# A change to a kernel

A Trainium2 kernel in Tile. Each change is traced through the code before it is run; then its result is given, and at the end why.

## The inputs

From the reference program:

~~~python
D_MODEL = 1024
BATCH = 1
SEQ = 1024
DEPTH = 1
DEC_BATCH = 1
DEC_SEQ = 1024
PAST_LEN = 128
D_MIX = D_MODEL
MLA_HEADS = 4
NOPE_DIM = 128
ROPE_DIM = 64
V_DIM = 128
QK_DIM = NOPE_DIM + ROPE_DIM
Q_LORA = 256
KV_LORA = 128
ROPE_THETA = 10000.0
Q_BLOCK = 128
MLA_WIDTH = MLA_HEADS * V_DIM
FOURIER_WIDTH = D_MIX - MLA_WIDTH
F_GROUPS = 8
F_GROUP_DIM = FOURIER_WIDTH // F_GROUPS
D_IN = Q_LORA + KV_LORA + ROPE_DIM + FOURIER_WIDTH
D_FF = int(math.ceil(8 * D_MODEL / 3 / 256) * 256)
N_MOD = 6
EPS = 1e-6
kernel_name = "hybrid_mla_fnet_adaln_encoder"
_drawn_inputs = setup_inputs
def setup_inputs(seed: int = 0) -> dict:
    key = jax.random.key(seed)
    ks = jax.random.split(key, 24)
    f32 = jnp.float32
    def nrm(k, shape, fan_in, mult=1.0):
        return jax.random.normal(k, shape, f32) * (mult * fan_in ** -0.5)
    def gain(k, shape):
        return 1.0 + 0.05 * jax.random.normal(k, shape, f32)
    return {
        "x_prompt": jax.random.normal(ks[0], (BATCH, SEQ, D_MODEL), f32),
        "x_sample": jax.random.normal(ks[1], (DEC_BATCH, DEC_SEQ, D_MODEL), f32),
        "c_prompt": jax.random.normal(ks[2], (BATCH, D_MODEL), f32),
        "c_sample": jax.random.normal(ks[3], (DEC_BATCH, D_MODEL), f32),
        "w_ada": nrm(ks[4], (DEPTH, D_MODEL, N_MOD * D_MODEL), D_MODEL, 0.5),
        "b_ada": 0.02 * jax.random.normal(ks[5], (DEPTH, N_MOD * D_MODEL), f32),
        "g_mix": gain(ks[6], (DEPTH, D_MODEL)),
        "w_in": nrm(ks[7], (DEPTH, D_MODEL, D_IN), D_MODEL),
        "g_q_lat": gain(ks[8], (DEPTH, Q_LORA)),
        "w_uq": nrm(ks[9], (DEPTH, Q_LORA, MLA_HEADS * QK_DIM), Q_LORA),
        "g_kv_lat": gain(ks[10], (DEPTH, KV_LORA)),
        "w_ukv": nrm(ks[11], (DEPTH, KV_LORA, MLA_HEADS * (NOPE_DIM + V_DIM)), KV_LORA),
        "w_four": nrm(ks[12], (DEPTH, F_GROUPS, F_GROUP_DIM, F_GROUP_DIM), F_GROUP_DIM),
        "w_out": nrm(ks[13], (DEPTH, D_MIX, D_MODEL), D_MIX),
        "g_ffn": gain(ks[14], (DEPTH, D_MODEL)),
        "w_gate": nrm(ks[15], (DEPTH, D_MODEL, D_FF), D_MODEL),
        "w_up": nrm(ks[16], (DEPTH, D_MODEL, D_FF), D_MODEL),
        "w_down": nrm(ks[17], (DEPTH, D_FF, D_MODEL), D_FF),
        "g_final": gain(ks[18], (D_MODEL,)),
    }
def setup_inputs(seed=0):
    import zlib
    import numpy as np
    out = dict(_drawn_inputs(seed))
    spreads = {}
    factors = {'b_ada': 2.799,
     'g_mix': 6.41,
     'g_q_lat': 8.0,
     'w_uq': 3.144,
     'g_kv_lat': 8.0,
     'g_ffn': 3.898}
    for name, (base, spread) in spreads.items():
        noise = np.random.default_rng([zlib.crc32(name.encode()), seed]).standard_normal(out[name].shape)
        drawn = base * np.exp(spread * noise) if base else spread * noise
        out[name] = __import__('jax').numpy.asarray(drawn.astype(out[name].dtype))
    for name, factor in factors.items():
        out[name] = (out[name] * factor).astype(out[name].dtype)
    return out
~~~

## The kernel

This version passes the check below. Parts that the changes do not touch are left out, as marked.

~~~python
import functools
import math
from contextlib import ExitStack
import numpy as np
import concourse.bass as bass
import concourse.tile as tile
from concourse import mybir
from concourse.masks import make_identity
from concourse._compat import with_exitstack
F32 = mybir.dt.float32
F32R = mybir.dt.float32r
BF16 = mybir.dt.bfloat16
# ... lines 13 to 17 left out
P = 128
D = 1024
N = 1024
NC = D // P
HEADS = 4
# ... lines 23 to 33 left out
NF = FF // P
# ... lines 35 to 47 left out
def hybrid_encoder_kernel(ctx: ExitStack, tc: tile.TileContext, a: dict):
    nc = tc.nc
    here = {}
    def rd(t):
        return t.bitcast(F32)
    def split(hi, lo, src, eng=None):
        here["a"] = nc.scalar.copy(hi, src).ins
        here["v"] = (eng or nc.vector).tensor_tensor(out=lo, in0=src, in1=rd(hi), op=ALU.subtract).ins
    def first(early, late):
        tc.add_manual_dep(late, early.name, mybir.DependencyInfo(mybir.DependencyClass.NoSync, mybir.DependencyReason.DATA),
                          reason="order")
    def behind():
        st = ExitStack()
        st.enter_context(tc.issue_after(here["a"]))
        st.enter_context(tc.issue_after(here["v"]))
        return st
    def mm3(out, lh, ll, rh, rl, first, last, cont=False):
        nc.tensor.matmul(out, lh, rh, start=first, stop=False, skip_group_check=cont)
        nc.tensor.matmul(out, lh, rl, start=False, stop=False, skip_group_check=cont)
        here["t"] = here["pe"] = nc.tensor.matmul(out, ll, rh, start=False, stop=last, skip_group_check=cont).ins
    const = ctx.enter_context(tc.tile_pool(name="const", bufs=1))
# ... lines 69 to 79 left out
    def rstd(ms, n, rest=None):
# ... lines 81 to 108 left out
    s2 = [const.tile([P, NC], F32, name=f"s2_{s}") for s in range(2)]
# ... lines 110 to 127 left out
    def sub(out, x, y, eng):
        return eng.tensor_tensor(out=out, in0=x, in1=y, op=ALU.subtract).ins
    def add(out, x, y, eng):
        eng.tensor_tensor(out=out, in0=x, in1=y, op=ALU.add)
# ... lines 132 to 153 left out
    zp = zpool.enter_context(tc.tile_pool(name="zp", bufs=1, side="right", reuse_waits="tile"))
# ... lines 155 to 161 left out
    w3 = P2.enter_context(tc.tile_pool(name="p1c", bufs=1, side="right", reuse_waits="tile"))
    with ExitStack() as st:
        p1b = st.enter_context(ExitStack())
        w2 = p1b.enter_context(tc.tile_pool(name="p1b", bufs=1, side="right", reuse_waits="tile"))
        w = st.enter_context(tc.tile_pool(name="p1", bufs=1, reuse_waits="tile"))
        pp = st.enter_context(tc.tile_pool(name="p1_ps", bufs=8, space=PSUM, reuse_waits="tile"))
# ... lines 168 to 172 left out
            return w.tile([P, 512], F32, tag="sk", name=name, bufs=3)
# ... lines 174 to 194 left out
        for tag, n, bufs in (("lq", 1024, 2), ("lq", 1024, 2), ("hl0", 2048, 1), ("gah1", 512, 1), ("hh1", 2048, 1),
                             ("eoh0", 1024, 1), ("eol0", 1024, 1), ("hl1", 2048, 1), ("gah0", 512, 1), ("sk", 512, 3),
                             ("sk", 512, 3), ("sk", 512, 3), ("eoh1", 1024, 1), ("eol1", 1024, 1), ("junk", 512, 1)):
# ... lines 198 to 216 left out
        def cols_load(g, i, *ts):
            n = 4 // len(ts)
            src = a["wada1"][g, i].rearrange("p (c n) -> p c n", n=512)
# ... lines 220 to 317 left out
                ga = [w.tile([P, 512], F32, tag=f"gah{s}", name="gah") for s in range(2)]
# ... lines 319 to 485 left out
        def z_finish(k, pz):
            mz = tiny.tile([P, 4], F32, name="mz")
            if k < 2 or k == nk - 1:
                sk = [stile("lat") for _ in range(2)]
            else:
                if k == 2:
                    st1["lat"] = w3.tile([P, 4, 512], F32, tag="hf", name="lat4", bufs=1)
                sk = [st1["lat"][:, 2 * (k % 2) + u, :] for u in range(2)]
# ... lines 494 to 543 left out
        def latents(k, u):
            s, j = pairs[k]
            ti = 4 * u + j
            sk = st1.pop(("sk", k, u))
# ... lines 548 to 576 left out
        def f_finish(k, i, pc):
# ... lines 578 to 589 left out
            if i == 0 and j == 1 and s == 1:
                po = bank()
# ... lines 592 to 652 left out
        wt.append([cols_load(0, i, wada_tile()) for i in range(2)])
# ... lines 654 to 660 left out
        wt.append([cols_load(2, i, wada_tile()) for i in range(2)])
# ... lines 662 to 790 left out
        wr = P2.enter_context(tc.tile_pool(name="praw", bufs=1, side="right", reuse_waits="tile"))
# ... lines 792 to 808 left out
        def zcos_split(s, eng=None):
# ... lines 810 to 826 left out
        def wm_half(s, g, h, pool, raw=None):
# ... lines 828 to 832 left out
            raw = wm_loads(s, g, h) if raw is None else raw
            for c in range(2):
                if h == 0:
                    split(wm[0][:, c, :], wm[1][:, c, :], raw[c])
                else:
                    nc.scalar.activation(wm[0][:, c, :], raw[c], AF.Copy, scale=cmask[:, 6:7])
                    nc.vector.scalar_tensor_tensor(out=wm[1][:, c, :], in0=raw[c], scalar=cmask[:, 6:7],
                                                   in1=rd(wm[0][:, c, :]), op0=ALU.mult, op1=ALU.subtract)
# ... lines 841 to 844 left out
        split(zxs[0], zxs[1], zx)
        z0 = zcos_split(0)
        for c in range(2):
            split(tb[0][0][:, c, :], tb[0][1][:, c, :], raws[0, c])
        st1["tables"] = here["v"], nc.scalar.copy(tcor, cor[:, :NTE]).ins
# ... lines 850 to 858 left out
        with behind():
            nyq_split()
        def first_mod():
            part = bank()
            mod2(part, scT, (0, 1), early2, 0, 1)
            mp = stile("modrow")
            nc.scalar.copy(mp, part)
# ... lines 866 to 868 left out
    S = {}
    def add_x(i):
        s, b, g = i // 8, i // 2 % 4, i % 2
        bs = slice(256 * b, 256 * b + 256)
        gs = slice(512 * g, 512 * g + 512)
        pc = tiny.tile([P, 1], F32, name="pc")
        place = nc.gpsimd.tensor_tensor(out=pc, in0=S["rr"], in1=S["rr"], op=ALU.add).ins
# ... lines 876 to 882 stand in the diff
        for i in range(2):
            nc.sync.dma_start(rd(lat[i]), lat_d[s][:, :, i, 2:4, :])
        for i in range(2):
            nc.sync.dma_start(rd(ckv[:, 4 * i : 4 * i + 4]), ckv_d[s][:, 4 * i : 4 * i + 4])
        S[s] = (lat, ckv)
    def load_q(s, b):
        ql = [e.tile([P, 2, 2, P], F32R, tag=f"ql{i}", name=f"ql{i}", bufs=2) for i in range(2)]
        for i in range(2):
            nc.sync.dma_start(rd(ql[i]), lat_d[s][:, 2 * b : 2 * b + 2, i, 0:2, :])
        S["q", s, b] = ql
    def rope_q(s, b, u, bankf):
        ql = S["q", s, b]
        ti = 2 * b + u
        us = slice(u * P, u * P + P)
        pq = bankf()
        for c in range(2):
            mm3(pq[:, :256], ql[0][:, u, c, :], ql[1][:, u, c, :], wq_h[:, c, 512:], wq_l[:, c, 512:], c == 0, c == 1)
        pv = pq[:, :256].rearrange("p (h r) -> p h r", h=HEADS)
        t1 = half("qt1").rearrange("p (k h r) -> p k h r", k=2, h=HEADS)
        cb = rc[:, ti : ti + 1, :].broadcast_to([P, HEADS, ROPE])
        sb = rs[:, ti : ti + 1, :].broadcast_to([P, HEADS, ROPE])
# ... lines 904 to 907 left out
        sk = e.tile([P, HEADS, P], F32R, tag="sk", name="qsk", bufs=2)
        nc.scalar.copy(sk[:, :, :64], t1[:, 0])
        nc.vector.tensor_tensor(out=sk[:, :, 64:], in0=t1[:, 0], in1=rd(sk[:, :, :64]), op=ALU.subtract)
        S["sk", s, b, u] = sk
    def rope_flip(s, b, u, bankf):
        sk = S.pop(("sk", s, b, u))
# ... lines 914 to 920 stand in the diff
        ql = S["q", s, b]
        pq = bankf()
        hs = slice(h * P, h * P + P)
# ... lines 924 to 934 stand in the diff
        ckv = e.tile([P, 8, 2, KVL], F32R, tag="ckv", name="ckv", bufs=1)
        ql = [e.tile([P, 2, 2, P], F32R, tag=f"ql{i}", name=f"ql{i}", bufs=2) for i in range(2)]
        rc = e.tile([P, 8, ROPE], F32, tag="rc", name="rc")
        rs = e.tile([P, 8, ROPE], F32, tag="rs", name="rs")
        S[0], S["q", 0, 0] = (lat, ckv), ql
        for i in range(2):
            last = nc.sync.dma_start(rd(ql[i]), lat_d[0][:, 0:2, i, 0:2, :]).ins
# ... lines 942 to 948 left out
        S["ld2"] = [(rd(lat[i]), lat_d[0][:, :, i, 2:4, :]) for i in range(2)]
        S["ld2"] += [(rd(ckv[:, i : i + 4]), ckv_d[0][:, i : i + 4]) for i in (0, 4)]
        return rc, rs
    E0 = ExitStack()
    e0 = E0.enter_context(tc.tile_pool(name="p3q", bufs=1, side="left", reuse_waits="tile"))
    wq_h = e0.tile([P, 2, 768], F32R, name="wq_h")
    wq_l = e0.tile([P, 2, 768], F32R, name="wq_l")
    with ExitStack() as st:
        early = st.enter_context(ExitStack())
        wa = early.enter_context(tc.tile_pool(name="p2a", bufs=1, reuse_waits="tile"))
        w = st.enter_context(tc.tile_pool(name="p2", bufs=1, side="right", reuse_waits="tile"))
        pp = st.enter_context(tc.tile_pool(name="p2_ps", bufs=1, space=PSUM, reuse_waits="tile"))
# ... lines 961 to 967 left out
        for tag, n, bufs in (("wm010", 2, 1), ("wm110", 2, 1), ("wn1", 1, 1), ("wn0", 1, 1), ("wm001", 2, 1), ("wnh", 1, 1),
                             ("B0", 2, 1), ("B1", 2, 1), ("A0", 2, 1), ("A1", 2, 1), ("wm101", 2, 1)):
# ... lines 970 to 979 left out
        def zsplit(s, zcos=None):
            zsin = [wa.tile([P, 4, NZS], F32R, tag=f"zs{i}", name=f"zsin{i}", bufs=1) for i in range(2)]
            if zcos is None:
                zcos = zcos_split(s)
            with behind() if s == 0 else ExitStack():
                for c in range(0, 4, 2):
                    split(zsin[0][:, c : c + 2], zsin[1][:, c : c + 2], zs[s][:, c : c + 2, :])
            zh[s] = (zcos, zsin)
        def dft(s):
            z = zh.pop(s)
            A = [w.tile([P, 2, 512], F32R, tag=f"A{i}", name=f"A{i}", bufs=1) for i in range(2)]
# ... lines 991 to 995 left out
            for q in (0, 2, 1) if s == 0 else (0, 1):
# ... lines 997 to 1000 left out
                pe, po = bank2("d" if q == 0 else "b"), bank2()
# ... lines 1002 to 1052 left out
        def prep_wm(s, gs, ready=None):
# ... lines 1054 to 1102 left out
        def load2(c, eng=nc.sync):
# ... lines 1104 to 1113 left out
        for s in range(2):
            for t in range(8):
                with tc.issue_after(S["ld"]) if s == 1 and t == 2 else ExitStack():
                    fourier_out(s, abn, (1, 2, 3, 0)[t % 4], t // 4)
                if s == 1 and t == 1:
# ... lines 1119 to 1122 left out
                    e = E3.enter_context(tc.tile_pool(name="p3e", bufs=1, side="left", reuse_waits="tile"))
                    rc, rs = stage3_loads()
                if s == 1 and 0 < t < 5:
                    with tc.issue_after(here["st"]):
                        nc.sync.dma_start(*S["ld2"].pop(0))
# ... lines 1128 to 1144 left out
                if s == 0:
                    with tc.issue_after(here["st"]):
                        if t == 0:
                            nc.sync.dma_start(rd(wq_l), wq_d)
# ... lines 1149 to 1154 left out
                    if t == 5:
                        ps2 = bank2("d")
                        mod2(ps2, scT, (2, 3), chunks, 2, 7)
                        with tc.issue_after(here["st"]):
# ... lines 1159 to 1163 left out
                    if t in (5, 7):
                        c = t // 2 - 2
                        with tc.issue_after(here["ea"]), tc.issue_after(here["ed"]):
                            split(wq_h[:, c, :], wq_l[:, c, :], rd(wq_l[:, c, :]))
# ... lines 1168 to 1175 left out
                wmr = prep_loads(1, 1)
                wn1 = prep_wn(1, 1, wmr[0])
    P2.close()
    zpool.close()
# ... lines 1180 to 1186 stand in the diff
        return tl_ps.tile([P, 4, P], dt, tag="t", name=name, bufs=2)
    def out_load(s, b, u):
        r0 = (2 * b + u) * P
# ... lines 1190 to 1203 stand in the diff
        (nc.gpsimd if (s, b) == (1, 2) else nc.sync).dma_start(x2_d[s][r0 : r0 + P, :], x2)
        ms = tiny.tile([P, 2], F32, name="ms2")
        xn = pool.tile([P, D], F32, tag="xn", name="xn", bufs=1)
        sq = nc.scalar.activation(xn, x2, AF.Square, scale=1.0 / 32.0, accum_out=ms[:, 0:1]).ins
        r = rstd(ms[:, 0:1], 1)
        here["n"] = sq, nc.vector.tensor_scalar(out=xn, in0=x2, scalar1=r[:, 0:1], scalar2=None, op0=ALU.mult).ins
        S["xn", s, b, u] = xn
    def flip_h(s, b, u):
        r0 = (2 * b + u) * P
        xn = S.pop(("xn", s, b, u))
        for g in range(2):
            ht = tl.tile([P, 4, P], F32, tag="ht", name="ht", bufs=2)
            pt = tbank("pht")
            for c in range(4):
                nc.tensor.transpose(pt[:, c, :], xn[:, (4 * g + c) * P : (4 * g + c + 1) * P], ident)
            for c in range(4):
                cc = 4 * g + c
                nc.scalar.activation(ht[:, c, :], pt[:, c, :], AF.Identity,
                                     bias=sh2[s][:, cc : cc + 1], scale=s2[s][:, cc : cc + 1])
            nc.sync.dma_start(h2_d[s][:, 4 * g : 4 * g + 4, r0 : r0 + P], ht)
    def out_step(s, b, i):
# ... lines 1225 to 1236 stand in the diff
        st.enter_context(E0)
        st.enter_context(E3)
        def scores(s, b, h, u):
            lat = S[s][0]
            qa, qp = S["qa", s, b, h], S["qp", s, b, u]
            us = slice(u * P, u * P + P)
            ps = pp.tile([P, N], F32, tag="s", name="ps_s", bufs=2)
            for g in range(2):
                gs = slice(4 * g, 4 * g + 4)
                o = ps[:, 512 * g : 512 * g + 512].rearrange("p (t q) -> p t q", t=4)
                nc.tensor.matmul(o, qa[0][:, us], lat[0][:, gs, 0, :], start=True, stop=False)
                nc.tensor.matmul(o, qa[0][:, us], lat[1][:, gs, 0, :], start=False, stop=False)
                nc.tensor.matmul(o, qa[1][:, us], lat[0][:, gs, 0, :], start=False, stop=False)
                nc.tensor.matmul(o, qp[:, h, :], lat[0][:, gs, 1, :], start=False, stop=False)
                nc.tensor.matmul(o, qp[:, h, :], lat[1][:, gs, 1, :], start=False, stop=True)
            mx = tiny.tile([P, 1], F32, name="mx")
            nb = tiny.tile([P, 1], F32, name="nb")
            sm = tiny.tile([P, 1], F32, name="sm")
            rr = tiny.tile([P, 1], F32, name="rr")
            nc.vector.tensor_reduce(out=mx, in_=ps, axis=AX.X, op=ALU.max)
# ... lines 1257 to 1263 stand in the diff
            S["p", s, b, h, u] = p
            S["rr"] = rr
        def flip_p(s, b, h, u):
            p = S.pop(("p", s, b, h, u))
# ... lines 1268 to 1271 left out
            for g in range(2):
                pt = tbank("ppt")
                for c in range(4):
                    nc.tensor.transpose(pt[:, c, :], p[:, (4 * g + c) * P : (4 * g + c + 1) * P], ident)
                split(pth[:, 4 * g : 4 * g + 4, i, :], ptl[:, 4 * g : 4 * g + 4, i, :], pt)
# ... lines 1277 to 1289 stand in the diff
            S["ga"] = e.tile([P, 512], F32, tag="gah", name="gah")
            nc.sync.dma_start(S["ga"], ga_d[32 * g + s, :].partition_broadcast(P))
        def comb_h(s, c):
            A = e.tile([P, 4, 512], F32, tag="lat00", name="hca")
# ... lines 1294 to 1296 left out
            a11, a21, a12, a22 = (A[:, i, :] for i in range(4))
            with tc.issue_after(here["p"]):
                add(B[:, 0, :], a21, a22, nc.gpsimd)
                sub(B[:, 1, :], B[:, 0, :], a11, nc.gpsimd)
                sub(B[:, 2, :], a11, a21, nc.gpsimd)
                sub(B[:, 3, :], a12, B[:, 1, :], nc.gpsimd)
                nc.gpsimd.dma_start(hc_d[s][:, c], B)
        def wv_load(s, g):
            gs = slice(512 * g, 512 * g + 512)
            raw4 = (w if s == 0 else e).tile([P, 4, 512], F32, tag=f"lat{1 - s}{g}", name="wvr4")
            for h in range(HEADS):
                raw = raw4[:, h, :]
                nc.sync.dma_start(raw, wo_d[:, h, gs])
                S["wv", h, g] = raw
        def wv_gate(i):
# ... lines 1312 to 1322 stand in the diff
                todo[0].append(lambda: gate_half(0, 0))
            todo[0].append(lambda g=g: wv_load(0, g))
# ... lines 1325 to 1338 stand in the diff
            todo[k].append(lambda i=i: add_x(i))
        for u in range(2):
            todo[60 + u].append(lambda u=u: out_load(1, 2, u))
# ... lines 1342 to 1353 stand in the diff
                scores(s, b, h, u)
                nxt = items[k + 8 - k % 8] if k + 8 - k % 8 < nit else None
                i = k % 8
                if nxt is not None:
# ... lines 1358 to 1365 left out
                if u == 1 and k + 1 < nit:
                    absorb_q(*items[k + 1][:3], gbank)
            if 0 <= k - 2 < nit and (k - 2) % 4 == 3:
                s, b, h, u = items[k - 2]
                values(s, b, h // 2)
                if k == nit + 1:
                    S["tail", 4], S["tail", 7] = here["v"], here["a"]
            if 0 <= k - 1 < nit:
                flip_p(*items[k - 1])
                if k == nit:
# ... lines 1376 to 1385 stand in the diff
    with ExitStack() as st:
        w = st.enter_context(tc.tile_pool(name="p5", bufs=1, reuse_waits="tile"))
        HK = (0, 5, 1, 6, 4, 3, 2)
# ... lines 1389 to 1399 stand in the diff
                k = HK[i]
                src = h2_d[s][:, HSRC[k][0] : HSRC[k][0] + 4, 512 * HSRC[k][1] : 512 * HSRC[k][1] + 512] \
                    if isinstance(HSRC[k], tuple) else hc_d[s][:, :, HSRC[k], :]
                if HSTAGE[s][i] is None:
                    raw[k] = [val() for _ in range(4)]
                    for c in range(4):
                        nc.sync.dma_start(raw[k][c], src[:, c, :])
                elif HSTAGE[s][i] == "X0":
                    raw[k] = [slot(c, "hx") for c in range(2)]
                    for c in range(2):
                        nc.sync.dma_start(raw[k][c], src[:, 2 * c : 2 * c + 2, :])
                else:
                    t = quad(HSTAGE[s][i])
                    for c in (0, 2):
                        nc.sync.dma_start(t[:, c : c + 2, :], src[:, c : c + 2, :])
# ... lines 1415 to 1417 left out
            for i in range(ahead):
# ... lines 1419 to 1421 left out
                if s == 0 and i == 0:
                    S["rgu"] = [slot(j, "rgu0") for j in range(2)]
# ... lines 1424 to 1428 left out
            for i, k in enumerate(HK):
                H[k] = [quad(f"H{k}{j}", F32R) for j in range(2)]
                for c in range(0, 4, n):
                    if HSTAGE[s][i] is None:
                        for cc in range(c, c + n):
                            with behind():
                                split(H[k][0][:, cc, :], H[k][1][:, cc, :], raw[k][cc])
                    else:
                        rk = raw[k][c // 2] if HSTAGE[s][i] == "X0" else raw[k][:, c : c + n, :]
                        with behind() if s == 1 else ExitStack():
                            split(H[k][0][:, c : c + n, :], H[k][1][:, c : c + n, :], rk)
                    if c + n == 4:
                        raw.pop(k)
                        if i in then:
                            load(then[i])
                    yield
# ... lines 1445 to 1451 stand in the diff
        def sums_w(b, out, eng):
            b11, b21, b12, b22 = b
            t3, t2, t4 = (out(i) for i in range(3))
            sub(t3, b22, b12, eng)
            sub(b12, b12, b11, eng)
            sub(t2, b22, b12, eng)
            here["s"] = sub(t4, b21, t2, eng)
            return [b11, t2, b21, t3, b12, t4, b22]
        def norm3(u, jk=None):
            x2 = S.pop(("x2", 1, 3, u))
            nc.gpsimd.dma_start(x2_d[1][(6 + u) * P : (7 + u) * P, :], x2)
            ms = tiny.tile([P, 2], F32, name="ms2")
            if jk is None:
                jk = tl.tile([P, D], BF16, tag="ht", name="jk", bufs=2)
            nc.scalar.activation(jk, x2, AF.Square, scale=1.0 / 32.0, accum_out=ms[:, 0:1])
            r = rstd(ms[:, 0:1], 1)
            return lambda: nc.vector.tensor_scalar(out=S["xn", 1, 3, u], in0=x2, scalar1=r[:, 0:1], scalar2=None, op0=ALU.mult)
        def flip2(b, xn, bankf, hts):
            for g in range(4):
                pt = bankf().rearrange("p (c u t) -> p c u t", c=2, u=2)
                for c in range(2):
                    for u in range(2):
                        nc.tensor.transpose(pt[:, c, u, :], xn[u][:, (2 * g + c) * P : (2 * g + c + 1) * P], ident)
                ht = hts(g).rearrange("p (c t) -> p c t", c=2)
                for c in range(2):
                    cc = 2 * g + c
                    nc.scalar.activation(ht[:, c, :], pt[:, c].rearrange("p u t -> p (u t)"), AF.Identity,
                                         bias=sh2[1][:, cc : cc + 1], scale=s2[1][:, cc : cc + 1])
                nc.sync.dma_start(h2_d[1][:, 2 * g : 2 * g + 2, 256 * b : 256 * b + 256], ht)
        H = {}
        xb = tail.enter_context(tc.tile_pool(name="p4x", bufs=1, side="right", reuse_waits="tile"))
        prep = prep_h(H, 0, 2)
        next(prep)
        r, wc = S.pop("rgu"), quad("H41")
        after_a, after_v = S.pop("tail")
        with tc.issue_after(after_a), tc.issue_after(after_v):
            next(prep)
            next(prep)
            first(here["a"], S.pop(("tail", 5)))
            first(here["v"], S.pop(("tail", 6)))
            first(here["v"], S.pop(("tail", 2)))
            first(here["v"], S["tail", 4])
            first(here["a"], S.pop(("tail", 7)))
        with tc.issue_after(S.pop(("tail", 4))):
            w0 = sums_w([r[i // 2][:, i % 2, :] for i in range(4)], lambda i: wc[:, i, :], nc.vector)
            first(here["s"], S["tail", 3])
            with tc.issue_after(S.pop(("tail", 3))):
                next(prep)
# ... lines 1500 to 1522 stand in the diff
            return pp.tile([P, 512], F32, tag="b", name="bank")
        def val():
            return w5.tile([P, 512], F32, tag="v", name="val", bufs=VALS)
        def hl(v):
            h = w5.tile([P, 512], F32R, tag="wh", name="wh", bufs=8)
            if "gf" not in S:
                S["gf"] = w5.tile([P, D], F32, name="gf")
                w5.tile([P, 2, 512], F32, tag="ga", name="tdb", bufs=1)
            l = w5.tile([P, 512], F32R, tag="wl", name="wl", bufs=8)
            split(h, l, v)
# ... lines 1533 to 1537 left out
        for s in range(2):
            def combos(n, first=False, ahead=0):
                f = order[n]
                if first and n == 1:
                    b = [val() for _ in range(4)]
                    for i, t in enumerate(b):
                        nc.sync.dma_start(t, a["wgu"][i // 2, f][:, 4 * (i % 2) : 4 * (i % 2) + 4, :].rearrange("p c m -> p (c m)"))
                    return b
                r = [slot(turn[0] + ahead + i, "rgu") for i in range(2)]
# ... lines 1547 to 1551 left out
            def comb_h(s, c):
                a11, a21, a12, a22 = (val() for _ in range(4))
                for t, e, u in ((a11, 0, 0), (a21, 0, 1), (a12, 4, 0), (a22, 4, 1)):
                    nc.sync.dma_start(t, h2_d[s][:, c + e, 512 * u : 512 * u + 512])
                sb = val()
                add(a22, a21, a22, nc.gpsimd)
                sub(sb, a22, a11, nc.gpsimd)
                sub(a21, a11, a21, nc.gpsimd)
                sub(a12, a12, sb, nc.gpsimd)
                for i, t in enumerate((a22, sb, a21, a12)):
                    nc.gpsimd.dma_start(hc_d[s][:, c, i, :], t)
            def down_combos(f):
# ... lines 1564 to 1566 left out
                r2 = slice((f + NF // 2) * P, (f + NF // 2) * P + P)
# ... lines 1568 to 1573 left out
                sub(b11, b12, b11, nc.gpsimd)
                nc.gpsimd.dma_start(t_d[1, f], b11)
                sub(t2, b22, b11, nc.gpsimd)
                nc.gpsimd.dma_start(t_d[2, f], t2)
                sub(b12, b22, b12, nc.gpsimd)
                nc.gpsimd.dma_start(t_d[3, f], b12)
                sub(b21, b21, t2, nc.gpsimd)
                nc.gpsimd.dma_start(t_d[0, f], b21)
            def prod(ps, k, wt, first):
                wh, wl = wt
                for c in range(4):
                    cs = slice(c * P, c * P + P)
                    mm3(ps, wh[:, cs], wl[:, cs], H[k][0][:, c, :], H[k][1][:, c, :], first and c == 0, c == 3, not first)
            def store_s(k, fi, v, eng):
                eng.dma_start(s_d[s][k, fi], v)
            def put_s(fi, A):
                a11, a12, a21, a22 = A[0, 0], A[0, 1], A[1, 0], A[1, 1]
# ... lines 1591 to 1594 left out
                add(v1, a21, a22, nc.gpsimd)
                store_s(4, fi, v1, nc.gpsimd)
                sub(a21, a11, a21, nc.gpsimd)
                store_s(6, fi, a21, nc.gpsimd)
                v2 = val()
                sub(v2, v1, a11, nc.gpsimd)
                store_s(5, fi, v2, nc.gpsimd)
                v4 = val()
                sub(v4, a12, v2, nc.gpsimd)
                store_s(2, fi, v4, nc.gpsimd)
            if s == 0:
                wts = [hl(w0[i]) for i in range(4)]
                with behind():
# ... lines 1608 to 1611 left out
            A = {}
            late = None
            for n, f in enumerate(order):
                cur, nxt = wts, []
                src = combos(n + 1, s == 0 and n == 0) if n + 1 < NF else None
                if late is not None:
# ... lines 1618 to 1622 left out
                        comb_h(1, n // 4 - 1) if n >= 5 else None
                def step(j, ps, k, first, src=src):
                    prod(ps, k, cur[j], first)
                    if s == 0 and n == 0:
# ... lines 1627 to 1633 stand in the diff
                                    next(prep, None)
                            if j == 1:
                                with behind():
                                    S.pop("n3")()
                            return
                        if j == 3:
                            src = S["w1"] = sums_w(src, lambda i: val(), nc.vector)
                        src = S["w1"]
                        for i in ((), (), (), (0, 1), (2, 3), (4,), (5, 6))[j]:
                            nxt.append(hl(src[i]))
                        if j == 6:
                            flip2(3, [S.pop(("xn", 1, 3, u)) for u in range(2)], bank, lambda g: val())
                    elif s == 1 and n == 0:
                        if j == 2:
                            with tc.issue_after(here["u2"]):
                                S["w1"] = sums_w(src, lambda i: val(), nc.vector)
                        with behind(), tc.issue_after(here["c"]) if j > 1 else ExitStack():
                            for i in ((), (), (0,), (1, 2), (3,), (4,), (5, 6))[j]:
                                nxt.append(hl(S["w1"][i]))
                        if j == 6:
                            S.pop("w1")
                    elif src is not None:
                        nxt.append(hl(src[j]))
                    if s == 0 and n == 1 and j == 2:
                        S.pop("w1", None)
                def pend():
                    if pending:
                        with behind():
                            pending.pop(0)()
# ... lines 1663 to 1665 left out
                here["c"] = nc.scalar.copy(p1, x).ins
# ... lines 1667 to 1689 left out
                if n % 2 == 1:
                    late = (n // 2, A)
                    A = {}
# ... lines 1693 to 1861 left out
            H = Hn
# ... lines 1863 to 1869 left out
    slots = _slots()
# ... lines 1871 to 1911 left out
    slots = _slots()
# ... lines 1913 to 1961 left out
~~~

## The check

Each version is built for the chip and then run in the instruction-level simulator with its race detector on. The run must end, and the outputs must be finite and agree with the reference within bounds. A version can fail by a data race, a semaphore race, a deadlock, NaN or inf, wrong values, a read of memory that it has not written, or a refusal by the build. The simulator fills memory that was never written with NaN and refuses most reads of bytes that still belong to an earlier tile. Tile gives a tile its slot at its first write; tiles of one tag take their slots in the order in which the code first writes them, while other ready work may be reordered; a deadlock over slots is found when the kernel is built. The race detector takes semaphore waits and drains, with what follows from them, as order. Queue order serves between TensorE's matmuls and transposes, except in the row-tile case below; on another engine it does not order a compute instruction's write after an earlier compute instruction's read, whatever the distance. It also counts as data races, when nothing orders them, two engines on one PSUM bank and 32-partition quadrant, reads included; two matmuls from different row tiles of one tiling mode into one bank and quadrant; and two Pool instructions in which different Q7 cores both read or both write the same 16 partitions, the cores being counted from each operand's start partition. A wait on an engine's compute instruction covers its earlier compute instructions. Most reads of SBUF or PSUM bytes last written under another tensor's name are refused, padding included.

## Change 1, to the kernel above

~~~diff
--- before.py
+++ after.py
@@ -876,7 +876,7 @@
         with tc.issue_after(place):
             nc.gpsimd.dma_start(fo_d[s][bs, gs], xs[s][bs, gs], accum_op=ALU.add)
     def half(name):
-        return e.tile([P, 512], F32, tag="hv", name=name, bufs=2)
+        return e.tile([P, 512], F32, tag="hv", name=name, bufs=1)
     def load_seq(s, lp=None):
         lat = [(e if s == 0 else lp).tile([P, 8, 2, P], F32R, tag=f"lat{s}{i}", name=f"lat{s}{i}") for i in range(2)]
         ckv = e.tile([P, 8, 2, KVL], F32R, tag="ckv", name="ckv", bufs=1)
@@ -914,7 +914,7 @@
         pt = bankf("pqt", F32R)
         for h in range(HEADS):
             nc.tensor.transpose(pt[:, h, :], sk[:, h, :], identr)
-        qp = e.tile([P, HEADS, P], F32R, tag="qp", name="qp", bufs=4)
+        qp = e.tile([P, HEADS, P], F32R, tag="qp", name="qp", bufs=3)
         nc.scalar.copy(qp, rd(pt))
         S["qp", s, b, u] = qp
     def absorb_q(s, b, h, bankf):
@@ -924,11 +924,11 @@
         for c in range(2):
             mm3(pq[:, :256].rearrange("p (u q) -> p u q", u=2), wq_h[:, c, hs], wq_l[:, c, hs], ql[0][:, :, c, :], ql[1][:, :, c, :],
                 c == 0, c == 1)
-        qa = [e.tile([P, 256], F32R, tag=f"qa{i}", name=f"qa{i}", bufs=3) for i in range(2)]
+        qa = [e.tile([P, 256], F32R, tag=f"qa{i}", name=f"qa{i}", bufs=2) for i in range(2)]
         split(qa[0], qa[1], pq[:, :256])
         S["qa", s, b, h] = qa
     def stage3_loads():
-        for tag, n, bufs in (("qp", 512, 4), ("hv", 512, 2), ("sk", 512, 2), ("gah", 512, 1), ("qa0", 256, 3), ("qa1", 256, 3),
+        for tag, n, bufs in (("qp", 512, 3), ("hv", 512, 1), ("sk", 512, 2), ("gah", 512, 1), ("qa0", 256, 2), ("qa1", 256, 2),
                              ("ckv", 2048, 1), ("ql0", 512, 2), ("ql1", 512, 2), ("rc", 512, 1), ("rs", 512, 1)):
             e.tile([P, n], F32, tag=tag, name=tag, bufs=bufs)
         lat = [e.tile([P, 8, 2, P], F32R, tag=f"lat0{i}", name=f"lat0{i}") for i in range(2)]
@@ -1180,7 +1180,7 @@
     tail = ExitStack()
     tl = tail.enter_context(tc.tile_pool(name="p4", bufs=1, side="right", reuse_waits="tile"))
     tl_ps = tail.enter_context(tc.tile_pool(name="p4_ps", bufs=1, space=PSUM, side="right", reuse_waits="tile"))
-    wv = [tl.tile([P, HEADS, D], F32R, tag=f"wv{i}", name=f"wv{i}") for i in range(2)]
+    wv = [tl.tile([P, 7, 2, 512], F32R, tag=f"wv{i}", name=f"wv{i}") for i in range(2)]
     def gbank():
         return tl_ps.tile([P, 512], F32, tag="g", name="gb", bufs=2)
     def tbank(name, dt=F32):
@@ -1190,14 +1190,56 @@
         x2 = tl.tile([P, D], F32, tag="x2", name="x2", bufs=2)
         nc.sync.dma_start(x2, fo_d[s][r0 : r0 + P, :])
         S["x2", s, b, u] = x2
-    def out_proj(s, b, u, g):
-        o, x2 = S["o", s, b], S["x2", s, b, u]
-        us = slice(u * P, u * P + P)
-        gs = slice(512 * g, 512 * g + 512)
+    PROD = ("m1", "m7", "m6", "m5", "m4", "m2", "m3")
+    WEIGHT = {"m1": 0, "m2": 1, "m3": 2, "m5": 3, "m6": 4, "m7": 5, "m4": 6}
+    def part(name, bufs=1):
+        return [tl.tile([P, 2, P], F32R, tag=f"{name}{i}", name=f"{name}{i}", bufs=bufs) for i in range(2)]
+    def rest(name):
+        return tl.tile([P, 2, P], F32, tag=name, name=name, bufs=1)
+    def low(t, src, eng):
+        here["a"] = nc.scalar.copy(t[0], src).ins
+        eng.tensor_tensor(out=t[1], in0=src, in1=rd(t[0]), op=ALU.subtract)
+    def left_half(s, b, po):
+        f = S["f", s, b] = {"a21": rest("fa"), "s3": rest("fs")}
+        o = S["o", s, b] = {"m1": part("oa")}
+        nc.scalar.copy(f["a21"], po[:, :, 1, :])
+        split(*o["m1"], po[:, :, 0, :])
+        sub(f["s3"], po[:, :, 0, :], f["a21"], nc.vector)
+    def right_half(s, b, po):
+        f, o = S["f", s, b], S["o", s, b]
+        for k, u in (("m2", 0), ("m4", 1)):
+            o[k] = part(("ob", "oc")[u])
+            split(*o[k], po[:, :, u, :])
+        s2, s4 = rest("ft"), rest("fu")
+        sub(s2, po[:, :, 1, :], f["s3"], nc.vector)
+        add(f["a21"], f["a21"], po[:, :, 1, :], nc.vector)
+        sub(s4, po[:, :, 0, :], s2, nc.vector)
+        for k, v in (("m6", s2), ("m5", f["a21"]), ("m3", s4)):
+            o[k] = part(f"o{k}")
+            low(o[k], v, nc.gpsimd)
+    def out_proj(s, b, i):
+        k = PROD[i]
+        o, x = S["o", s, b], [S.get(("x2", s, b, u)) for u in range(2)]
+        lh, ll = o.pop(k)
+        wi = WEIGHT[k]
         pm = gbank()
-        for h in range(HEADS):
-            mm3(pm, o[0][:, h, us], o[1][:, h, us], wv[0][:, h, gs], wv[1][:, h, gs], h == 0, h == HEADS - 1)
-        here["v"] = nc.vector.tensor_tensor(out=x2[:, gs], in0=x2[:, gs], in1=pm, op=ALU.add).ins
+        for c in range(2):
+            mm3(pm, lh[:, c, :], ll[:, c, :], wv[0][:, wi, c, :], wv[1][:, wi, c, :], c == 0, c == 1)
+        if k == "m1":
+            S["u"] = tl.tile([P, 512], F32, tag="u", name="u", bufs=1)
+            nc.scalar.copy(S["u"], pm)
+            o["m7"] = part("oa")
+            low(o["m7"], S.pop(("f", s, b))["s3"], nc.gpsimd)
+        def to(u, g, v, eng=None):
+            t = x[u][:, 512 * g : 512 * g + 512]
+            here["v" if eng is None else "p"] = (eng or nc.vector).tensor_tensor(out=t, in0=t, in1=v, op=ALU.add).ins
+        for u, g in {"m1": ((0, 0),), "m7": ((1, 0), (1, 1)), "m5": ((1, 1), (0, 1)), "m4": ((1, 0),), "m2": ((0, 0),),
+                     "m3": ((0, 1),)}.get(k, ()):
+            to(u, g, pm)
+        if k == "m6":
+            here["v"] = nc.vector.tensor_tensor(out=S["u"], in0=S["u"], in1=pm, op=ALU.add).ins
+            for u, g in ((1, 0), (1, 1), (0, 1)):
+                to(u, g, S["u"], nc.gpsimd)
     def norm2(s, b, u, pool):
         r0 = (2 * b + u) * P
         x2 = S.pop(("x2", s, b, u))
@@ -1225,12 +1267,12 @@
         if i == 0:
             out_load(s, b, 0)
             out_load(s, b, 1)
-        if i % 2 == 0:
-            out_proj(s, b, i // 4, i // 2 % 2)
-        if i in (2, 6):
-            norm2(s, b, i // 4, tl)
-        if i == 4:
-            flip_h(s, b, 0)
+        if i < 7:
+            out_proj(s, b, i)
+        if i in (4, 6):
+            norm2(s, b, 3 - i // 2, tl)
+        if i == 6:
+            flip_h(s, b, 1)
     with ExitStack() as st:
         w = st.enter_context(tc.tile_pool(name="p3", bufs=1, side="right", reuse_waits="tile"))
         pp = st.enter_context(tc.tile_pool(name="p3_ps", bufs=1, space=PSUM, reuse_waits="tile"))
@@ -1257,7 +1299,7 @@
             ins = nc.vector.tensor_scalar(out=nb, in0=mx, scalar1=-SCALE, scalar2=None, op0=ALU.mult).ins
             if "late" in S:
                 first(ins, S.pop("late"))
-            p = w.tile([P, N], F32, tag="p", name="p", bufs=3)
+            p = w.tile([P, N], F32, tag="p", name="p", bufs=2)
             nc.scalar.activation(p, ps, AF.Exp, bias=nb, scale=SCALE, accum_out=sm)
             nc.vector.reciprocal(rr, sm)
             nc.vector.tensor_scalar(out=p, in0=p, scalar1=rr[:, 0:1], scalar2=None, op0=ALU.mult)
@@ -1277,13 +1319,10 @@
         def values(s, b, j):
             ckv = S[s][1]
             pth, ptl = (t.rearrange("p c i q -> p c (i q)") for t in S.pop(("pt", s, b, j)))
-            if j == 0:
-                S["o", s, b] = [tl.tile([P, HEADS, 256], F32R, tag=f"o{i}", name=f"o{i}b{s}{b}", bufs=3) for i in range(2)]
-            o = S["o", s, b]
             po = gbank()
             for c in range(8):
                 mm3(po, ckv[:, c, 0, :], ckv[:, c, 1, :], pth[:, c], ptl[:, c], c == 0, c == 7)
-            split(o[0][:, 2 * j : 2 * j + 2, :], o[1][:, 2 * j : 2 * j + 2, :], po.rearrange("p (h q) -> p h q", h=2))
+            (left_half, right_half)[j](s, b, po.rearrange("p (h u q) -> p h u q", h=2, u=2))
         items = [(s, b, h, u) for s in range(2) for b in range(4) for h in range(HEADS) for u in range(2)]
         nit = len(items)
         def gate_half(s, g):
@@ -1312,11 +1351,16 @@
             h, g = i % 4, i // 4
             with tc.issue_after(here["p"]):
                 nc.gpsimd.tensor_tensor(out=S["wv", h, g], in0=S["wv", h, g], in1=S["ga"], op=ALU.mult)
-        def wv_split(i):
-            h, g = i % 4, i // 4
-            gs = slice(512 * g, 512 * g + 512)
-            with behind():
-                split(wv[0][:, h, gs], wv[1][:, h, gs], S.pop(("wv", h, g)))
+        def wv_split(k, blk):
+            wi = WEIGHT[k]
+            for c in range(2):
+                with behind():
+                    split(wv[0][:, wi, c, :], wv[1][:, wi, c, :], S["wv", 2 * (blk // 2) + c, blk % 2])
+        def wv_sum(out, x, y):
+            for c in range(2):
+                o, x_, y_ = (S["wv", 2 * (blk // 2) + c, blk % 2] for blk in (out, x, y))
+                with tc.issue_after(here["p"]):
+                    here["p"] = sub(o, x_, y_, nc.gpsimd)
         todo = {k: [] for k in range(nit)}
         for g in range(2):
             if g == 0:
@@ -1325,14 +1369,16 @@
             if g == 0:
                 todo[33].append(lambda: gate_half(1, 0))
             todo[33 + g].append(lambda g=g: wv_load(1, g))
-        for i in range(8):
-            todo[39 + i // 2 + i // 4].append(lambda i=i: wv_split(i))
-            todo[37 + i // 4 * 4].append(lambda i=i: wv_gate(i))
-            todo[5 + i // 4 * 4].append(lambda i=i: wv_gate(i))
-            if i == 3:
-                todo[6].append(lambda: gate_half(0, 1))
-                todo[38].append(lambda: gate_half(1, 1))
-            todo[6 + i // 2 + 2 * (i // 4)].append(lambda i=i: wv_split(i))
+        for q, k0 in enumerate((4, 36)):
+            for i in range(8):
+                todo[k0 + i // 4].append(lambda i=i: wv_gate(i))
+                if i == 3:
+                    todo[k0].append(lambda q=q: gate_half(q, 1))
+            for d, k, blk, sums in ((2, "m1", 0, ((0, 1, 0), (1, 3, 1))), (4, "m7", 1, ()), (4, "m3", 3, ((3, 3, 0),)),
+                                    (5, "m6", 3, ()), (6, "m5", 0, ()), (6, "m2", 2, ((2, 2, 3),)), (7, "m4", 2, ())):
+                todo[k0 + d].append(lambda k=k, blk=blk: wv_split(k, blk))
+                for out, x, y in sums:
+                    todo[k0 + d].append(lambda out=out, x=x, y=y: wv_sum(out, x, y))
         for c, k in enumerate((49, 53, 57, 61)):
             todo[k].append(lambda c=c: comb_h(0, c))
         for i, k in enumerate((6, 8, 10, 12, 17, 18, 19, 25, 26, 27, 33, 34, 35, 41, 42, 43)):
@@ -1342,12 +1388,11 @@
         for k in range(nit + 4):
             if k >= nit:
                 i = k - nit
-                out_proj(1, 2, i // 2, i % 2)
+                for j in ((0, 1), (2, 3), (4,), (5, 6))[i]:
+                    out_proj(1, 2, j)
                 S["tail", i] = here["v"]
                 if i == 2:
-                    first(S["tail", 4], here["v"])
-                if i == 1:
-                    norm2(1, 2, 0, tl)
+                    norm2(1, 2, 1, tl)
                     S["tail", 5], S["tail", 6] = here["n"]
             if k < nit:
                 s, b, h, u = items[k]
@@ -1376,10 +1421,10 @@
                     S["tail"] = here["a"], here["v"]
             m = k - 10
             if 0 < m <= 8 * NOUT and m % 8 == 0:
-                flip_h(*divmod(m // 8 - 1, 4), 1)
+                flip_h(*divmod(m // 8 - 1, 4), 0)
             if 0 <= m < 8 * NOUT:
                 out_step(*divmod(m // 8, 4), m % 8)
-                if m % 8 in (2, 6) and k + 1 < nit:
+                if m % 8 in (4, 6) and k + 1 < nit:
                     S["late"] = here["n"][1]
             for f in todo.get(k, ()):
                 f()
@@ -1389,11 +1434,12 @@
         HSRC = {0: (0, 0), 1: (4, 0), 3: (4, 1), 4: 0, 5: 1, 6: 2, 2: 3}
         HSTAGE = (("H20", "H21", "H30", "H31", "H20", "H21", "X0"), ("H20", "H21", "H30", "H31", "H30", "H20", None))
         def quad(tag, dt=F32):
-            return w.tile([P, 4, 512], dt, tag=tag, name=tag, bufs=1)
+            return (S["w6"] if tag[:2] == "H6" else w).tile([P, 4, 512], dt, tag=tag, name=tag, bufs=1)
         def slot(i, name="draw"):
             return w.tile([P, 2, 512], F32, tag=f"X{i % 4}", name=name, bufs=1)
         for tag in ("H20", "X0", "X1", "H21", "H30", "H31", "H00", "H41", "H01", "H50", "H51", "H10", "H11", "H40", "H60", "H61"):
-            quad(tag) if tag[0] == "H" else [slot(2 * int(tag[1]) + i) for i in range(2)]
+            if tag[:2] != "H6":
+                quad(tag) if tag[0] == "H" else [slot(2 * int(tag[1]) + i) for i in range(2)]
         def prep_h(H, s, n):
             raw = {}
             def load(i):
@@ -1445,7 +1491,7 @@
         def x3_load():
             for u in range(2):
                 xn = slot(2 + u, "xn3").rearrange("p a b -> p (a b)")
-                x2 = tl.tile([P, D], F32, tag="o0", name="x3", bufs=3) if u == 0 else xn
+                x2 = xn
                 nc.sync.dma_start(x2, fo_d[1][(6 + u) * P : (7 + u) * P, :])
                 S["x2", 1, 3, u] = x2
                 S["xn", 1, 3, u] = xn
@@ -1500,23 +1546,26 @@
                 next(prep)
         S["jk3"] = wc[:, 3, :]
         r = wc = None
-        norm2(1, 2, 1, xb)
+        norm2(1, 2, 0, xb)
         def prep_step(n):
             with tc.issue_after(here["v"]):
                 for _ in range(n):
                     next(prep, None)
-        for n in range(4):
-            out_proj(1, 3, n // 2, n % 2)
-            if n == 1:
-                norm3(0)()
-            prep_step((2, 0, 0, 0)[n])
-            if n == 1:
+        for n in range(7):
+            out_proj(1, 3, n)
+            if n == 4:
+                norm3(1)()
+            prep_step((0, 2, 0, 0, 0, 0, 0)[n])
+            if n == 4:
                 hts = quad("H40")
                 flip2(2, [S.pop(("xn", 1, 2, u)) for u in range(2)], lambda: tbank("pht").rearrange("p a b -> p (a b)"),
                       lambda g: hts[:, g, :])
                 hts = None
         tail.close()
         tail.close()
+        S["w6"] = st.enter_context(tc.tile_pool(name="p5c", bufs=1, reuse_waits="tile"))
+        for i in range(2):
+            quad(f"H6{i}")
         w5 = st.enter_context(tc.tile_pool(name="p5b", bufs=1, side="right", reuse_waits="tile"))
         pp = st.enter_context(tc.tile_pool(name="p5_ps", bufs=8, space=PSUM, reuse_waits="tile"))
         def bank():
@@ -1627,7 +1676,7 @@
                         if j == 0:
                             cur.extend(hl(v) for v in w0[4:])
                             w0.clear()
-                            S["n3"] = norm3(1, S.pop("jk3").bitcast(BF16))
+                            S["n3"] = norm3(0, S.pop("jk3").bitcast(BF16))
                         if j < 3:
                             with behind():
                                 for _ in range(2):
~~~

### Trace

1. The hunks in order.
- `half`: tag "hv" goes from bufs 2 to 1.
- `rope_flip`: tag "qp" goes from 4 to 3.
- `absorb_q`: tags "qa0"/"qa1" go from 3 to 2. `stage3_loads` repeats these counts.
- `wv`: two tiles become [P, 7, 2, 512].
- `out_proj` is rewritten as seven products, with `part` (tags oa, ob, oc, om6, om5, om3, each 0/1, bufs 1), `rest` (fa, fs, ft, fu, bufs 1) and "u".
- `out_step`: seven products, norm2 for row 1 at i=4 and row 0 at i=6, flip_h for row 1.
- `scores`: tag "p" goes from 3 to 2.
- `values`: calls `left_half` or `right_half`, and tags o0/o1 (bufs 3) disappear.
- `wv_split`/`wv_sum` and their schedule are new.
- Tail of the item loop: `out_proj(1, 2, j)` in groups (0,1), (2,3), (4), (5,6).
- Stage 5: H60/H61 move to a later pool, x3 shares xn, the (1,3) loop has seven products, and norm3 swaps rows.

2. Is the algebra right? `left_half` gives m1 = a11 and s3 = a11 - a21. `right_half` gives s2 = a22 - s3 = a21 + a22 - a11, then a21 + a22 in `fa`, then s4 = a12 - s2. The products are m1=a11, m2=a12, m3=s4, m4=a22, m5=a21+a22, m6=s2 and m7=s3. `to` adds m1 and m2 to (0,0). It adds U = m1+m6 to three blocks, m7 to row 1, m5 to column 1, m4 to (1,0) and m3 to (0,1). This is the Winograd combination, provided the fourth weight is b21 - T2.

3. Do the weights match? Blocks 0 to 3 are b11, b12, b21, b22.
- d=2: splits b11, then block 0 = b12 - b11 = T1 and block 1 = b22 - b12 = T3.
- d=4: splits T3 for m7 and b22 for m3, then block 3 = b22 - T1 = T2.
- d=5: splits T2 for m6.
- d=6: splits T1 for m5 and b21 for m2, then block 2 = b21 - T2.
- d=7: splits that for m4.

Every block is split before its overwrite, and Tile orders those accesses. The values agree.

4. Engine legality. `low(..., nc.gpsimd)` reads the rest tiles, which are in SBUF. The Pool adds in `to` take S["u"], also in SBUF. All PSUM readers here (`po`, `pm`) are ACT or DVE. The Trainium skill (PSUM page) bars GpSimd from PSUM, and no new Pool operand lies there. Each DVE op has at most one PSUM input: `sub(f["s3"], po, f["a21"])` has one, and S["u"] += pm has one.

5. Row order at the end of a block. After i=4 (m4), row 1 has received m7, U, m5 and m4, so norm2 on u=1 is complete. After i=6, row 0 has m1, U, m5, m2 and m3. `S.get` tolerates row 1 being popped before m2 and m3, which touch only u=0. This is in order.

6. Slots of the single-buffer tags over the main loop. `values(s,b,0)` runs where k-2 = 8B+3, so k = 8B+5, with B = 4s+b. `values(s,b,1)` runs at k = 8B+9. `out_step` starts at k = 8B+10 with m1, and m7 is filled inside that same call by `o["m7"] = part("oa")`.
- First trips, B=0: m1 of block 0 is written at k=5, its product runs at 10, m7 takes "oa" at 10 and is read at 11. Block 1 writes "oa" at 13.
- Middle trip, B=3: m1 at 29, product at 34, m7 read at 35, next m1 at 37.

So the tag order is m1(B), m7(B), m1(B+1), and one slot suffices. For the right half, block 0's last product is at k=16 and block 1's `right_half` is at k=17, which is also consistent.

7. The last trips. Is the spacing kept for (1,2), B=6? Its m1 is written at k=53 and its right half at k=57. Its products are called by the `k >= nit` branch with nit = 2*4*4*2 = 64, so m1 and m7 are at k=64. The definition of NOUT is left out, but an `out_step` for (1,2) would pop the same products twice from `o`, so the tail call must be its only one.

Meanwhile (1,3), B=7, reaches `values(1,3,0)` at k = 61: items[59] is (1,3,1,1) and 59 % 4 = 3. There `left_half(1,3)` calls `part("oa")` and splits into it. The code order of first writes on "oa0"/"oa1" is therefore m1(1,2) at 53, m1(1,3) at 61, m7(1,2) at 64, m7(1,3) in stage 5.

8. Can reordering rescue it? With one slot:
- m1(1,3) may take the slot once the m1(1,2) product has been read. That product can be moved ahead, since its operands are ready.
- m7(1,2) is next in the tag, so it needs m1(1,3) released. The reader of m1(1,3) is `out_proj(1,3,0)` in stage 5.
- That product writes `pm = gbank()`, tag "g" with bufs 2. The tiles of this tag are first written in code order, and the pm of `out_proj(1,2,1)` stands before it.
- The pm of `out_proj(1,2,1)` is first written by `mm3` with lh, ll = m7(1,2), which has no slot yet.

The chain closes: m7(1,2) waits for the release of m1(1,3), that waits for product (1,3,0), that waits its turn on "g" behind product (1,2,1), and that waits for m7(1,2).

9. A second route to the same knot. `left_half(1,3)` also writes `rest("fs")`, whose single slot holds s3 of (1,2). Its last reader is `low(o["m7"], S.pop(("f", s, b))["s3"], nc.gpsimd)` at k=64, which needs the "oa" slot. So s3(1,3) is stuck behind the same blocked m7(1,2). The removed o0/o1 tags had three buffers per block, so (1,2) and (1,3) could both be alive; the new single buffers do not allow it.

10. Remaining places. Right half of (1,3) at k=65: "ob" and "oc" wait for products m2 and m4 of (1,2) at 66 and 67, a wait that alone needs only a free "g" slot; it does not undo step 8. In bytes per partition, wv grows 24576, the old o tags free 24576, and the new parts, rests and u add 18432. The hv, qp and qa cuts free 6144 and p frees 4096. The net in stage 3 is +8192, and the pool totals are in left-out lines, so no space verdict follows.

11. Weighing. Algebra, weights, engines and the first 61 trips hold. The tag cycle at k=61 against k=64 follows from counts alone, on every schedule that keeps the first writes of a tag in code order. An overflow of space would be a build refusal, but no printed total supports one. The forecast is a deadlock over slots found while the kernel is built, on "oa" between m1 of (1,3) and m7 of (1,2).

Verdict before the run: it deadlocks (chance of passing: 5 in 100).

### Result

The version deadlocked.

~~~text
DeadlockException: Deadlock detected!
Tile oa0_8075 (needed by I-8077, InstTensorCopy from kernel.py::1200) is waiting for a slot of tag 'oa0' (without tag= or offset=, a tile's tag is its name) of pool 'p4' (bufs=1); all of that tag's slots are held by oa0_7963.
Tile fs_7962 (needed by I-7968, InstTensorTensor from kernel.py::129) is waiting for a slot of tag 'fs' (without tag= or offset=, a tile's tag is its name) of pool 'p4' (bufs=1); all of that tag's slots are held by fs_7417.
If the tiles on a line above must be live at the same time, raise bufs= for their tag or give some of them another tag.
  line 2006, in kernel: with _tile.TileContext(nc) as tc:
~~~

## Trying a fix

Steps 8 and 9 found this. `oa0_8075` is m7 of (1,2), `oa0_7963` m1 of (1,3), and `fs_7417` is s3 of (1,2). `part("oa")` in `out_proj` is the fault: m7 must inherit m1's own tiles, ahead of (1,3) and without added bytes.

~~~diff
--- before.py
+++ after.py
@@ -1229,5 +1229,5 @@
             S["u"] = tl.tile([P, 512], F32, tag="u", name="u", bufs=1)
             nc.scalar.copy(S["u"], pm)
-            o["m7"] = part("oa")
+            o["m7"] = lh, ll
             low(o["m7"], S.pop(("f", s, b))["s3"], nc.gpsimd)
         def to(u, g, v, eng=None):
~~~

With m7 written over m1 after its product, m1 of (1,3) waits only for m7 of (1,2). Meanwhile its `po` holds one "g" slot and the other serves products m1 and m7; then "fs" is free too. No bytes are added. Remaining risks are the reversed `first` edges at the tail, which recount without a cycle, and stage totals in left-out lines. Passing is more likely than not. Chance of passing: 72 in 100.

The patched version passed the check.

The run confirms that writing m7 over m1's own tiles removes the deadlock; the reversed `first` edges and the space totals raised no fault. It was not run on a chip. The patch cures the fault: m7 still comes from s3, and every product and buffer count stays. It gives up any overlap of m7's fill with the m1 product, which the single slot already ruled out. The printed lines show no other place to mend.

## Why change 1 failed

The rule comes from the check's text: tiles of one tag are first written in code order. A refill that asks for a new tile therefore queues behind every first write of its tag that stands earlier in the code, even when the tile that it replaces belongs to its own block.

The kernel before the change gave tags o0 and o1 bufs=3, with one tile of each per block and no refill inside a product; only `x3_load` took one more tile, on o0.

On a chip. The build stops while the instructions are being ordered, so no program exists and nothing reaches a chip.

The trace in hindsight. Step 8 decided it, on step 7's order 53, 61, 64; the message confirms the "oa" and "fs" ends. It does not name "g"; that link follows from the rule on first writes and the printed calls. Step 9 is false in "three buffers per block": each tag had three slots and one tile per block. Step 10 is false in "products m2 and m4 of (1,2) at 66 and 67": PROD[4] is m4, at 66, and PROD[5] is m2, at 67. Its byte counts recount correctly. Step 3 is false in "Every block is split before its overwrite": block 1 becomes T3 with b12 never split, which is harmless, since no product takes b12 itself and both sums that use it read it first. Step 7 inferred NOUT, whose definition is left out. In the patched version m7 of (1,2) asks for no new slot, so s3 can be read for it and step 9's second knot goes too.

To carry over. When a change puts a late second fill on a tag, list that tag's first writes in code order through the last blocks, where the schedule differs from the steady loop, and check that each holder's last reader can run before the fill that needs its slot.
